# A change to a kernel

A Trainium2 kernel in Tile. Each change is traced through the code before it is run; then its result is given, and at the end why.

## The inputs

From the reference program:

~~~python
D_MODEL = 1024
BATCH = 1
SEQ = 512
DEPTH = 1
D_MIX = D_MODEL
ATTN_HEAD_DIM = 64
ATTN_HEADS = (D_MIX // 2) // ATTN_HEAD_DIM
ATTN_KV_HEADS = 2
ATTN_WIDTH = ATTN_HEADS * ATTN_HEAD_DIM
ATTN_KV_WIDTH = ATTN_KV_HEADS * ATTN_HEAD_DIM
WINDOW = 128
BLOCK = 128
ROPE_THETA = 10000.0
GLA_HEADS = 4
GLA_WIDTH = D_MIX - ATTN_WIDTH
GLA_DV = GLA_WIDTH // GLA_HEADS
GLA_DK = GLA_DV // 2
GLA_QK_WIDTH = GLA_HEADS * GLA_DK
GLA_GATE_RANK = 16
GLA_GATE_TAU = 16.0
GLA_CHUNK = 64
D_FF = 2816
PLE_DIM = 256
EPS = 1e-6
IN_SIZES = (ATTN_WIDTH, ATTN_KV_WIDTH, ATTN_KV_WIDTH,
            GLA_QK_WIDTH, GLA_QK_WIDTH, GLA_WIDTH, GLA_GATE_RANK, GLA_WIDTH)
D_IN = sum(IN_SIZES)
kernel_name = "hymba_swa_sink_gla_macaron_ple"
_drawn_inputs = setup_inputs
def setup_inputs(seed: int = 0) -> dict:
    key = jax.random.key(seed)
    ks = jax.random.split(key, 24)
    L, D, F = DEPTH, D_MODEL, D_FF
    def w(k, shape, fan_in):
        return jax.random.normal(k, shape, jnp.float32) * (fan_in ** -0.5)
    def gain(k, shape):
        return 1.0 + 0.05 * jax.random.normal(k, shape, jnp.float32)
    return {
        "x": jax.random.normal(ks[0], (BATCH, SEQ, D), jnp.float32),
        "p": jax.random.normal(ks[1], (L, BATCH, SEQ, PLE_DIM), jnp.float32),
        "ffn1_norm": gain(ks[2], (L, D)),
        "ffn1_w_gate": w(ks[3], (L, D, F), D),
        "ffn1_w_up": w(ks[4], (L, D, F), D),
        "ffn1_w_down": w(ks[5], (L, F, D), F),
        "mix_norm": gain(ks[6], (L, D)),
        "w_in": w(ks[7], (L, D, D_IN), D),
        "q_norm": gain(ks[8], (L, ATTN_HEAD_DIM)),
        "k_norm": gain(ks[9], (L, ATTN_HEAD_DIM)),
        "attn_sinks": 0.5 * jax.random.normal(ks[10], (L, ATTN_HEADS), jnp.float32),
        "gla_w_gate_up": w(ks[11], (L, GLA_GATE_RANK, GLA_QK_WIDTH), GLA_GATE_RANK),
        "gla_b_gate": 0.1 * jax.random.normal(ks[12], (L, GLA_QK_WIDTH), jnp.float32),
        "gla_out_norm": gain(ks[13], (L, GLA_DV)),
        "w_out": w(ks[14], (L, D_MIX, D), D_MIX),
        "ffn2_norm": gain(ks[15], (L, D)),
        "ffn2_w_gate": w(ks[16], (L, D, F), D),
        "ffn2_w_up": w(ks[17], (L, D, F), D),
        "ffn2_w_down": w(ks[18], (L, F, D), F),
        "ple_gate_norm": gain(ks[19], (L, D)),
        "ple_w_gate": w(ks[20], (L, D, D), D),
        "ple_w_proj": w(ks[21], (L, PLE_DIM, D), PLE_DIM),
        "ple_norm": gain(ks[22], (L, D)),
    }
def setup_inputs(seed=0):
    import zlib
    import numpy as np
    out = dict(_drawn_inputs(seed))
    spreads = {}
    factors = {'q_norm': 8.0,
     'k_norm': 8.0,
     'attn_sinks': 187.463,
     'gla_b_gate': 3.75,
     'gla_out_norm': 3.096,
     'ffn2_norm': 3.39,
     'ple_gate_norm': 20.548,
     'ple_norm': 8.035}
    for name, (base, spread) in spreads.items():
        noise = np.random.default_rng([zlib.crc32(name.encode()), seed]).standard_normal(out[name].shape)
        drawn = base * np.exp(spread * noise) if base else spread * noise
        out[name] = __import__('jax').numpy.asarray(drawn.astype(out[name].dtype))
    for name, factor in factors.items():
        out[name] = (out[name] * factor).astype(out[name].dtype)
    return out
~~~

## The kernel

This version passes the check below.

~~~python
from contextlib import ExitStack
import numpy as np
import concourse.bass as bass
from concourse import mybir
from concourse.masks import make_identity
F32 = mybir.dt.float32
F32R = mybir.dt.float32r
I32 = mybir.dt.int32
AF = mybir.ActivationFunctionType
ALU = mybir.AluOpType
AX = mybir.AxisListType
P = 128
S = 512
NT = S // P
D = 1024
KC = D // P
F = 2816
NF = F // P
EPS = 1e-6
NEG = -3.0e38
LEVELS = (64, 32, 16, 8, 4, 2, 1)
GROUPS = ((0, 8), (8, 16), (16, 22))
class Weights:
    def __init__(self, nc, rawp, ringp, ahead):
        self.nc, self.rawp, self.ringp, self.ahead = nc, rawp, ringp, ahead
        self.units, self.where, self.tiles = [], {}, {}
        self.done = self.loaded = 0
        self.raws = []
    def add(self, keys, shape, loads, views, after=None):
        for k in keys:
            self.where[k] = len(self.units)
        self.units.append((keys, shape, loads, views))
    def add_cols(self, name, w, c0, nf):
        keys = [(name, c0 // P + i) for i in range(nf)]
        src = w[:, c0:c0 + nf * P].rearrange("(k p) c -> p k c", p=P)
        self.add(keys, [P, KC, nf * P], [(slice(0, P), src)], [
            (lambda r, i=i: r[:, :, i * P:(i + 1) * P]) for i in range(nf)])
    def add_rows(self, name, w, k0, nk, c0, n, tag=None):
        src = w[k0 * P:(k0 + nk) * P, c0:c0 + n].rearrange("(k p) c -> p k c", p=P)
        keys = [(name, c0 if tag is None else tag, k0 + i) for i in range(0, nk, 2)]
        self.add(keys, [P, nk, n], [(slice(0, P), src)], [
            (lambda r, i=i: r[:, i:i + 2, :]) for i in range(0, nk, 2)])
    def load(self):
        nc = self.nc
        keys, shape, loads, views = self.units[self.loaded]
        n = shape[1] * shape[2]
        u = self.loaded
        self.loaded += 1
        raw_t = self.rawp.tile([P, 2048], F32, name=f"wraw{u}", tag="wraw")
        raw = raw_t[:, :n].rearrange("p (k c) -> p k c", k=shape[1])
        for sl, src in loads:
            d = raw
            if isinstance(sl, tuple):
                d, sl = raw[:, :, sl[1]], sl[0]
            nc.sync.dma_start(out=d[sl], in_=src)
        self.raws.append(raw)
    def split(self):
        nc = self.nc
        u = self.done
        while self.loaded <= u:
            self.load()
        keys, shape, loads, views = self.units[u]
        raw = self.raws[u]
        self.done += 1
        for i, (k, view) in enumerate(zip(keys, views)):
            v = view(raw)
            a, b = v.shape[1], v.shape[2]
            hi_t = self.ringp.tile([P, 1024], F32R, name=f"whi{u}_{i}", tag="whi")
            lo_t = self.ringp.tile([P, 1024], F32R, name=f"wlo{u}_{i}", tag="wlo")
            hi = hi_t[:, :a * b].rearrange("p (a b) -> p a b", a=a)
            lo = lo_t[:, :a * b].rearrange("p (a b) -> p a b", a=a)
            nc.scalar.copy(hi, v)
            nc.vector.tensor_sub(lo, v, hi.bitcast(F32))
            self.tiles[k] = (hi, lo)
    def get(self, key, ahead=None):
        want = min(self.where[key] + 1 + (self.ahead if ahead is None else ahead), len(self.units))
        while self.done < want:
            self.split()
        return self.tiles[key]
def hymba_kernel(tc, A, out):
    nc = tc.nc
    ctx = ExitStack()
    pool = lambda name, bufs=1, **kw: ctx.enter_context(tc.tile_pool(name=name, bufs=bufs, **kw))
    cst = pool("cst")
    xp = pool("xp")
    rawp = pool("rawp", 2)
    ringp = pool("ringp", 5)
    smp = pool("smp", 4)
    w4p = pool("w4p", 4)
    psp = pool("psp", 1, space=bass.MemoryType.PSUM)
    drp = pool("drp", 1, space=bass.MemoryType.DRAM)
    def psA(name):
        return psp.tile([P, 512], F32, name=name, tag="psA", bufs=2)
    def psT(name):
        return psp.tile([P, 512], F32, name=name, tag="psT", bufs=4)
    def psG(name):
        return psp.tile([P, 512], F32, name=name, tag="psG", bufs=2)
    def w4(name):
        return w4p.tile([P, 1024], F32, name=name, tag="w4")
    def small(name, n):
        return smp.tile([P, 16], F32, name=name, tag="sm", bufs=16)[:, :n]
    def mm(o, l, r, start, stop_, **kw):
        nc.tensor.matmul(o, lhsT=l, rhs=r, start=start, stop=stop_, **kw)
    def mm3(o, l, r, start, stop_):
        mm(o, l[0], r[0], start, False)
        mm(o, l[0], r[1], False, False)
        mm(o, l[1], r[0], False, stop_)
    idn = cst.tile([P, P], F32, name="idn")
    make_identity(nc, idn)
    nhalf = cst.tile([P, 16], F32, name="nhalf")
    nc.gpsimd.memset(nhalf, -0.5)
    def gain_tile(name):
        t = w4(f"gain_{name}")
        nc.gpsimd.dma_start(out=t, in_=A[name].partition_broadcast(P))
        return t
    hpool = ExitStack()
    hp = hpool.enter_context(tc.tile_pool(name="hp1", bufs=1, reuse_waits="tile"))
    h = [hp.tile([P, D], F32, name=f"h{t}") for t in range(NT)]
    W = Weights(nc, rawp, ringp, 4)
    def add_ffn(i):
        g, u, d = A[f"ffn{i}_w_gate"], A[f"ffn{i}_w_up"], A[f"ffn{i}_w_down"]
        for f0, f1 in GROUPS:
            for f in range(f0, f1, 2):
                W.add_cols(f"g{i}", g, f * P, 2)
                W.add_cols(f"u{i}", u, f * P, 2)
            for c0 in (0, 512):
                for f in range(f0, f1, 4):
                    W.add_rows(f"d{i}", d, f, min(4, f1 - f), c0, 512)
    W.add_rows("ple", A["ple_w_proj"], 0, 2, 0, 512)
    W.add_rows("ple", A["ple_w_proj"], 0, 2, 512, 512)
    add_ffn(1)
    win = A["w_in"]
    for k0 in (0, 4):
        ab = win[k0 * P:(k0 + 4) * P, :].rearrange("(k p) c -> p k c", p=P)
        W.add([("kvr", 0, k0), ("kvr", 0, k0 + 2)], [P, 4, 272],
              [((slice(0, P), slice(0, 256)), ab[:, :, 512:768]),
               ((slice(0, P), slice(256, 272)), ab[:, :, 1792:1808])],
              [lambda r: r[:, 0:2, :], lambda r: r[:, 2:4, :]])
    for k0 in (0, 4):
        W.add_rows("aq", win, k0, 4, 0, 512)
    W.add_cols("in", win, 768, 2)
    W.add_cols("in", win, 1024, 2)
    for k0 in (0, 4):
        W.add_rows("gv", win, k0, 4, 1280, 512)
    for k0 in (0, 4):
        W.add_rows("gog", win, k0, 4, 1808, 512)
    for c0 in (0, 512):
        wo = A["w_out"][:, c0:c0 + 512]
        W.add([("wo", c0, 0), ("wo", c0, 2)], [P, 4, 512],
              [(slice(g * 64, g * 64 + 64), wo[g * 256:(g + 1) * 256, :].rearrange("(k d) c -> d k c", d=64))
               for g in range(2)],
              [lambda r: r[:, 0:2, :], lambda r: r[:, 2:4, :]])
        W.add_rows("wo", A["w_out"], 4, 4, c0, 512)
    add_ffn(2)
    for c0 in (0, 512):
        for k0 in (0, 4):
            W.add_rows("pg", A["ple_w_gate"], k0, 4, c0, 512)
    def split_psum(hi, lo, ps):
        nc.scalar.copy(hi, ps)
        nc.vector.tensor_sub(lo, ps, hi.bitcast(F32))
    def rms_scale(ms, n, name):
        rs = small(f"rs_{name}", n)
        nc.gpsimd.tensor_tensor(rs, ms, nhalf[:, :n], op=ALU.pow)
        return rs
    def norm(t, gain, nT, name):
        nrm = w4(f"nrm_{name}{t}")
        ss = small(f"ss_{name}{t}", 2)
        for c in range(2):
            sl = slice(c * 512, c * 512 + 512)
            nc.scalar.activation(nrm[:, sl], h[t][:, sl], AF.Square, scale=1.0 / 32.0, accum_out=ss[:, c:c + 1])
        ms = small(f"ms_{name}{t}", 1)
        nc.vector.scalar_tensor_tensor(ms, ss[:, 0:1], EPS, ss[:, 1:2], ALU.add, ALU.add)
        rs = rms_scale(ms, 1, f"{name}{t}")
        nc.vector.scalar_tensor_tensor(nrm, h[t], rs, gain, ALU.mult, ALU.mult)
        for b in range(2):
            ps = psT(f"ntr_{name}{t}_{b}")
            for k in range(4):
                nc.tensor.transpose(ps[:, k * P:(k + 1) * P], nrm[:, (4 * b + k) * P:(4 * b + k + 1) * P], idn)
            psv = ps.rearrange("p (k c) -> p k c", k=4)
            dst = [x[:, 4 * b:4 * b + 4, t * P:(t + 1) * P] for x in nT]
            split_psum(dst[0], dst[1], psv)
    def norm_pair(p, name):
        return (p.tile([P, KC, S], F32R, name=f"nhi_{name}", tag="nhi"),
                p.tile([P, KC, S], F32R, name=f"nlo_{name}", tag="nlo"))
    def tokens(t):
        return slice(t * P, (t + 1) * P)
    def gemm_ts(ps, xT, t, tiles):
        n = len(tiles)
        for j, (wh, wl) in enumerate(tiles):
            for i in range(2):
                k = 2 * j + i
                mm3(ps, (xT[0][:, k, tokens(t)], xT[1][:, k, tokens(t)]), (wh[:, i, :], wl[:, i, :]),
                    k == 0, k == 2 * n - 1)
    def ffn(i, nT, p, done):
        first = True
        for f0, f1 in GROUPS:
            acts = {}
            for fa in range(f0, f1, 2):
                fs = (fa, fa + 1)
                wts = [(W.get((f"g{i}", f)), W.get((f"u{i}", f))) for f in fs]
                pss = [(psT(f"pg{i}_{f}"), psT(f"pu{i}_{f}")) for f in fs]
                halves = ((0, 256), (256, 512)) if first else ((0, 512),)
                first = False
                for a, b in halves:
                    for j in range(2):
                        for m in range(2):
                            wh, wl = wts[j][m]
                            for k in range(KC):
                                mm3(pss[j][m][:, a:b], (wh[:, k, :], wl[:, k, :]),
                                    (nT[0][:, k, a:b], nT[1][:, k, a:b]), k == 0, k == KC - 1)
                for j, f in enumerate(fs):
                    pg, pu = pss[j]
                    sg = p.tile([P, S], F32, name=f"sg{i}_{f}", tag="sg", bufs=2)
                    nc.scalar.activation(sg, pg, AF.Silu)
                    af = p.tile([P, S], F32, name=f"af{i}_{f}", tag="af", bufs=2)
                    nc.vector.tensor_mul(af, pu, sg)
                    ahi = p.tile([P, S], F32R, name=f"ahi{i}_{f}", tag="ahi", bufs=8)
                    alo = p.tile([P, S], F32R, name=f"alo{i}_{f}", tag="alo", bufs=8)
                    nc.scalar.copy(ahi, af)
                    nc.vector.tensor_sub(alo, af, ahi.bitcast(F32))
                    acts[f] = (ahi, alo)
            for c0 in (0, 512):
                tiles = [W.get((f"d{i}", c0, f)) for f in range(f0, f1, 2)]
                for t in range(NT):
                    ps = psA(f"pd{i}_{f0}_{c0}_{t}")
                    for j, (wh, wl) in enumerate(tiles):
                        for q in range(2):
                            f = f0 + 2 * j + q
                            ah, al = acts[f]
                            mm3(ps, (ah[:, tokens(t)], al[:, tokens(t)]), (wh[:, q, :], wl[:, q, :]),
                                f == f0, f == f1 - 1)
                    hs = h[t][:, c0:c0 + 512]
                    nc.vector.scalar_tensor_tensor(hs, ps, 0.5, hs, ALU.mult, ALU.add)
                    if c0 and f1 == NF:
                        done(t)
    emb_d = [drp.tile([P, D], F32, name=f"emb_d{t}") for t in range(NT)]
    nT1 = norm_pair(xp, "f1")
    with tc.tile_pool(name="plep", bufs=1, reuse_waits="tile") as plep:
        praw = plep.tile([P, NT, 256], F32, name="praw")
        nc.sync.dma_start(out=praw, in_=A["p"].rearrange("(t p) c -> p t c", p=P))
        W.load()
        nc.sync.dma_start(out=h[0], in_=A["x"][0:P, :])
        W.load()
        for t in range(1, NT):
            nc.sync.dma_start(out=h[t], in_=A["x"][t * P:(t + 1) * P, :])
        g1 = gain_tile("ffn1_norm")
        pT = (plep.tile([P, 2, S], F32R, name="pThi"), plep.tile([P, 2, S], F32R, name="pTlo"))
        for k in range(2):
            ps = psA(f"ptr{k}")
            for t in range(NT):
                nc.tensor.transpose(ps[:, tokens(t)], praw[:, t, k * P:(k + 1) * P], idn)
            split_psum(pT[0][:, k, :], pT[1][:, k, :], ps)
        wpe = [W.get(("ple", c0, 0), 0) for c0 in (0, 512)]
        for t in range(NT):
            norm(t, g1, nT1, "f1")
        eo = [plep.tile([P, D], F32, name=f"eo{t}") for t in range(NT)]
        sse = small("sse", 8)
        for c in range(2):
            sl = slice(c * 512, c * 512 + 512)
            for t in range(NT):
                ps = (psT, psA)[t % 2](f"pe{c}_{t}")
                gemm_ts(ps, pT, t, [wpe[c]])
                nc.scalar.activation(eo[t][:, sl], ps, AF.Square, scale=1.0 / 32.0,
                                     accum_out=sse[:, 2 * t + c:2 * t + c + 1])
                nc.vector.tensor_copy(eo[t][:, sl], ps)
        W.get(("u1", 0), 0)
        ple_g = gain_tile("ple_norm")
        sse = sse.rearrange("p (t c) -> p t c", c=2)
        ms = small("mse", 4)
        nc.vector.scalar_tensor_tensor(ms, sse[:, :, 0], EPS, sse[:, :, 1], ALU.add, ALU.add)
        rs = rms_scale(ms, 4, "e")
        for t in range(NT):
            nc.vector.scalar_tensor_tensor(eo[t], eo[t], rs[:, t:t + 1], ple_g, ALU.mult, ALU.mult)
            nc.gpsimd.dma_start(out=emb_d[t], in_=eo[t])
    def cload(name, shape, dtype=F32, src=None, dst=None):
        t = cst.tile(shape, dtype, name=f"c_{name}")
        nc.gpsimd.dma_start(out=t, in_=A[name] if src is None else src)
        return t
    amask = cload("amask", [P, 256])
    lmask = cload("lmask", [P, 7, 64], I32)
    tri = cload("tri", [P, P])
    wup = cst.tile([17, 256], F32, name="wup")
    nc.gpsimd.dma_start(out=wup[0:16, :], in_=A["gla_w_gate_up"])
    nc.gpsimd.dma_start(out=wup[16:17, :], in_=A["gla_b_gate"])
    sink = cload("attn_sinks", [P, 8], src=A["attn_sinks"].partition_broadcast(P))
    gdv = cload("gla_out_norm", [P, 128], src=A["gla_out_norm"].partition_broadcast(P))
    nsink = cst.tile([P, 8], F32, name="nsink")
    nc.vector.tensor_scalar_mul(nsink, sink, -1.0)
    gqk = cst.tile([P, 2, 64], F32, name="gqk")
    nc.gpsimd.dma_start(out=gqk[:, 0, :], in_=A["q_norm"].partition_broadcast(P))
    nc.gpsimd.dma_start(out=gqk[:, 1, :], in_=A["k_norm"].partition_broadcast(P))
    nc.vector.tensor_scalar_mul(gqk[:, 1, :], gqk[:, 1, :], 8.0)
    rtab = []
    for w in range(2):
        cs = cst.tile([P, NT, 64], F32, name=f"rc{w}")
        sn = cst.tile([P, NT, 64], F32, name=f"rsn{w}")
        nc.gpsimd.dma_start(out=cs, in_=A["rcos"].rearrange("(t p) c -> p t c", p=P))
        nc.gpsimd.dma_start(out=sn, in_=A["rsin"].rearrange("(t p) c -> p t c", p=P))
        gb = gqk[:, w, :]
        nc.vector.tensor_mul(cs, cs, gb.unsqueeze(1).broadcast_to([P, NT, 64]))
        for a, b in ((0, 32), (32, 0)):
            nc.vector.tensor_mul(sn[:, :, a:a + 32], sn[:, :, a:a + 32],
                                 gb[:, b:b + 32].unsqueeze(1).broadcast_to([P, NT, 32]))
        rtab.append((cs, sn))
    with tc.tile_pool(name="ffn1p", bufs=1, reuse_waits="tile") as fp:
        gm = gain_tile("mix_norm")
        nTm = norm_pair(xp, "mix")
        h_d = [drp.tile([P, D], F32, name=f"h_d{t}") for t in range(NT)]
        def after1(t):
            norm(t, gm, nTm, "mx")
            nc.sync.dma_start(out=h_d[t], in_=h[t])
        ffn(1, nT1, fp, after1)
    hpool.close()
    mx = tc.tile_pool(name="mixp", bufs=1, reuse_waits="tile")
    mp = mx.__enter__()
    araw = mp.tile([P, 4, S], F32, name="araw")
    gv = [mp.tile([P, 512], F32, name=f"gv{t}") for t in range(NT)]
    def t2(name):
        return mp.tile([P, 512], F32, name=name, tag="t2", bufs=6)
    def heads(x):
        return x.rearrange("p (a d) -> p a d", d=64)
    def head_scale(src, name):
        sq = t2(f"sq_{name}")
        nc.scalar.activation(sq, src, AF.Square)
        ss = small(f"qs_{name}", 8)
        nc.vector.reduce_sum(ss, heads(sq), AX.X)
        nc.vector.tensor_scalar_add(ss, ss, 64.0 * EPS)
        return rms_scale(ss, 8, f"q_{name}")
    def rotate(x, tab, wide, name):
        t1 = t2(f"r1_{name}")
        tt = t2(f"r2_{name}")
        cs, sn = tab
        nc.vector.tensor_mul(wide(t1, 0, 64), wide(x, 0, 64), cs(0, 64))
        nc.vector.tensor_mul(wide(tt, 0, 32), wide(x, 32, 32), sn(0, 32))
        nc.vector.tensor_mul(wide(tt, 32, 32), wide(x, 0, 32), sn(32, 32))
        nc.vector.tensor_add(t1, t1, tt)
        return t1
    kall = t2("kall")
    vr = mp.tile([P, NT, 144], F32, name="vr")
    tiles = [W.get(("kvr", 0, k)) for k in (0, 2, 4, 6)]
    for t in range(NT):
        ps = psA(f"kvr{t}")
        gemm_ts(ps[:, :272], nTm, t, tiles)
        nc.vector.tensor_copy(kall[:, tokens(t)], ps[:, 0:128])
        nc.scalar.copy(vr[:, t, :], ps[:, 128:272])
    rs = head_scale(kall, "k")
    kn = t2("kn")
    nc.vector.tensor_mul(heads(kn), heads(kall), rs.unsqueeze(2).broadcast_to([P, 8, 64]))
    kr = rotate(kn, [lambda a, n, x=x: x[:, :, a:a + n].unsqueeze(2).broadcast_to([P, NT, 2, n]) for x in rtab[1]],
                lambda x, a, n: x.rearrange("p (t h d) -> p t h d", t=NT, h=2)[:, :, :, a:a + n], "k")
    kT = mp.tile([P, S], F32, name="kT")
    ps = psT("ktr")
    for t in range(NT):
        nc.tensor.transpose(ps[:, tokens(t)], kr[:, tokens(t)], idn)
    nc.scalar.copy(kT, ps)
    glT = t2("glT")[0:17, :]
    nc.gpsimd.memset(glT, 1.0)
    ps = psG("gltr")
    for t in range(NT):
        nc.tensor.transpose(ps[0:16, tokens(t)], vr[:, t, 128:144], idn)
    nc.scalar.copy(glT[0:16, :], ps[0:16, :])
    la = w4("la")
    lb = w4("lb")
    for a in range(2):
        ps = psG(f"gx{a}")
        for b in range(2):
            mm(ps[:, b * 256:(b + 1) * 256], glT[:, tokens(2 * a + b)], wup, True, True)
        sl = slice(a * 512, a * 512 + 512)
        nc.scalar.activation(lb[:, sl], ps, AF.Abs)
        nc.scalar.activation(lb[:, sl], lb[:, sl], AF.Exp, scale=-1.0)
        nc.scalar.activation(lb[:, sl], lb[:, sl], AF.Ln, bias=1.0)
        nc.vector.scalar_tensor_tensor(la[:, sl], ps, 0.0, lb[:, sl], ALU.min, ALU.subtract)
    bT = mp.tile([P, 2, S], F32, name="bT")
    for a in range(2):
        ps = psG(f"cum{a}")
        for t in range(NT):
            mm(ps[:, tokens(t)], la[:, t * 256 + a * P:t * 256 + (a + 1) * P], tri, True, True)
        nc.scalar.copy(bT[:, a, :], ps)
    qTs = {}
    aq_tiles = [W.get(("aq", 0, k)) for k in (0, 2, 4, 6)]
    def queries(n):
        ps = psA(f"aq{n}")
        gemm_ts(ps, nTm, n, aq_tiles)
        rs = head_scale(ps, f"q{n}")
        qn = t2(f"qn{n}")
        qv = qn.rearrange("p (h g d) -> p g h d", h=4, g=2)
        src = ps.rearrange("p (g h d) -> p g h d", h=4, g=2)
        rb = rs.unsqueeze(2).broadcast_to([P, 8, 64])
        for g in range(2):
            nc.vector.tensor_mul(qv[:, g], src[:, g], rb[:, 4 * g:4 * g + 4, :])
        qr = rotate(qn, [lambda a, m, x=x: x[:, n, a:a + m].unsqueeze(1).broadcast_to([P, 8, m]) for x in rtab[0]],
                    lambda x, a, m: heads(x)[:, :, a:a + m], f"q{n}")
        ps = psT(f"qtr{n}")
        for k in range(4):
            nc.tensor.transpose(ps[:, tokens(k)], qr[:, tokens(k)], idn)
        qT = mp.tile([P, 512], F32, name=f"qT{n}", tag="qT", bufs=4)
        nc.scalar.copy(qT, ps)
        qTs[n] = qT.rearrange("p (a c) -> p a c", a=4)
    es_ = {}
    def scores(u):
        n, g = divmod(u, 2)
        gs = slice(g * 64, g * 64 + 64)
        k0 = (n - 1) * P if n else 0
        nk = 256 if n else 128
        e = mp.tile([P, 4, 256], F32, name=f"e{n}_{g}", tag="e", bufs=3)
        mxt = small(f"mx{n}_{g}", 4)
        den = small(f"den{n}_{g}", 4)
        for a in range(2):
            sc = psT(f"sc{n}_{g}_{a}").rearrange("p (a c) -> p a c", a=2)
            for b in range(2):
                mm(sc[:, b, :nk], qTs[n][gs, 2 * a + b, :], kT[gs, k0:k0 + nk], True, True)
            nc.vector.tensor_add(e[:, 2 * a:2 * a + 2, :nk], sc[:, :, :nk],
                                 amask[:, 256 - nk:].unsqueeze(1).broadcast_to([P, 2, nk]))
        nc.vector.reduce_max(mxt, e[:, :, :nk], AX.X)
        negm = small(f"nm{n}_{g}", 4)
        nc.vector.scalar_tensor_tensor(negm, mxt, -1.0, nsink[:, 4 * g:4 * g + 4], ALU.mult, ALU.min)
        es = small(f"es{n}_{g}", 4)
        nc.vector.tensor_add(es, negm, sink[:, 4 * g:4 * g + 4])
        nc.scalar.activation(es, es, AF.Exp)
        for a in range(4):
            nc.scalar.activation(e[:, a, :nk], e[:, a, :nk], AF.Exp, bias=negm[:, a:a + 1],
                                 accum_out=den[:, a:a + 1])
        nc.vector.tensor_add(den, den, es)
        rden = small(f"rd{n}_{g}", 4)
        nc.vector.reciprocal(rden, den)
        nc.vector.tensor_mul(e[:, :, :nk], e[:, :, :nk], rden.unsqueeze(2).broadcast_to([P, 4, nk]))
        es_[u] = e
    def weighted(u):
        n, g = divmod(u, 2)
        gs = slice(g * 64, g * 64 + 64)
        e = es_.pop(u)
        kbs = (0, 1) if n else (0,)
        pbs = []
        for kb in kbs:
            pt = psT(f"pt{n}_{g}_{kb}")
            for a in range(4):
                nc.tensor.transpose(pt[:, tokens(a)], e[:, a, kb * P:(kb + 1) * P], idn)
            pb = mp.tile([P, 512], F32, name=f"pb{n}_{g}_{kb}", tag="pb", bufs=4)
            (nc.scalar.copy if kb == 0 else nc.vector.tensor_copy)(pb, pt)
            pbs.append(pb)
        pv = psT(f"pv{n}_{g}")
        for kb in kbs:
            mm(pv[gs, :], vr[:, n - len(kbs) + 1 + kb, g * 64:g * 64 + 64], pbs[kb], kb == 0, kb == kbs[-1])
        nc.scalar.copy(araw[gs, :, tokens(n)], pv[gs].rearrange("p (a c) -> p a c", a=4))
    gqT = mp.tile([P, 2, S], F32, name="gqT")
    gkT = mp.tile([P, 2, S], F32, name="gkT")
    bF, qF, kF = (x.rearrange("p a s -> p (a s)") for x in (bT, gqT, gkT))
    def gla_qk(j):
        wh, wl = W.get(("in", 6 + j))
        ps = psA(f"gqk{j}")
        for k in range(KC):
            mm3(ps, (wh[:, k, :], wl[:, k, :]), (nTm[0][:, k, :], nTm[1][:, k, :]), k == 0, k == KC - 1)
        if j < 2:
            nc.scalar.activation(gqT[:, j, :], ps, AF.Copy, bias=0.0, scale=0.125)
        else:
            nc.scalar.copy(gkT[:, j - 2, :], ps)
    gv_tiles, gog_tiles, gog = [], [], []
    def gla_v(t):
        if not gv_tiles:
            gv_tiles.extend(W.get(("gv", 1280, k)) for k in (0, 2, 4, 6))
        ps = psA(f"gv_{t}")
        gemm_ts(ps, nTm, t, gv_tiles)
        nc.scalar.copy(gv[t], ps)
    def gla_gate(t):
        if not gog_tiles:
            gog_tiles.extend(W.get(("gog", 1808, k)) for k in (0, 2, 4, 6))
        ps = psA(f"gog_{t}")
        gemm_ts(ps, nTm, t, gog_tiles)
        g = mp.tile([P, 512], F32, name=f"gog{t}", tag="qT", bufs=4)
        nc.scalar.copy(g, ps)
        gog.append(g)
    Ac = [mp.tile([P, 8, 64], F32, name=f"Ac{p}") for p in range(2)]
    At = [w4(f"At{p}").rearrange("p (n c) -> p n c", c=P) for p in range(2)]
    def gla_clear():
        for p in range(2):
            nc.gpsimd.memset(Ac[p], 0.0)
            nc.gpsimd.memset(At[p][64:128, :, 0:64], 0.0)
    def gla_level(li):
        s = LEVELS[li]
        X = w4(f"X{s}")
        Xv, bv, kv, qv = (x.rearrange("p (n c) -> p n c", c=2 * s) for x in (X, bF, kF, qF))
        ref = bv[:, :, s - 1:s].broadcast_to([P, 512 // s, s])
        lo, hi = slice(0, s), slice(s, 2 * s)
        nc.vector.tensor_sub(Xv[:, :, lo], ref, bv[:, :, lo])
        nc.vector.tensor_sub(Xv[:, :, hi], bv[:, :, hi], ref)
        nc.scalar.activation(X, X, AF.Exp)
        nc.vector.tensor_mul(Xv[:, :, lo], Xv[:, :, lo], kv[:, :, lo])
        nc.vector.tensor_mul(Xv[:, :, hi], Xv[:, :, hi], qv[:, :, hi])
        for p in range(2):
            pr = slice(p * 64, p * 64 + 64)
            psv = psG(f"gr{s}_{p}").rearrange("p (n c) -> p n c", c=64)
            for n in range(8):
                if s == 64:
                    mm(psv[0:64, n, :], X[pr, n * P:n * P + 64], X[pr, n * P + 64:n * P + P], True, True)
                else:
                    for j in range(2):
                        x = X[pr, n * P + j * 64:n * P + j * 64 + 64]
                        mm(psv[j * 64:j * 64 + 64, n, :], x, x, True, True)
            if s == 64:
                nc.scalar.copy(At[p][0:64, :, 64:128], psv[0:64])
            else:
                nc.vector.copy_predicated(Ac[p], lmask[:, li - 1, :].unsqueeze(1).broadcast_to([P, 8, 64]), psv)
    def gla_diagonal():
        for p in range(2):
            pr = slice(p * 64, p * 64 + 64)
            psv = psG(f"gd_{p}").rearrange("p (n c) -> p n c", c=64)
            for n in range(8):
                for j in range(2):
                    sl = slice(n * P + j * 64, n * P + j * 64 + 64)
                    mm(psv[j * 64:j * 64 + 64, n, :], kF[pr, sl], qF[pr, sl], True, True)
            nc.vector.copy_predicated(Ac[p], lmask[:, 6, :].unsqueeze(1).broadcast_to([P, 8, 64]), psv)
    def gla_scores_out():
        for p in range(2):
            nc.scalar.copy(At[p][0:64, :, 0:64], Ac[p][0:64])
            nc.scalar.copy(At[p][64:128, :, 64:128], Ac[p][64:128])
    qb = mp.tile([P, 2, S], F32, name="qb")
    ebl = mp.tile([P, 8], F32, name="ebl")
    kdT = mp.tile([P, 3, 2, P], F32, name="kdT")
    St = [None] * NT
    def gla_decay():
        qbF = qb.rearrange("p a s -> p (a s)")
        bC = bF.rearrange("p (n c) -> p n c", c=P)
        nc.scalar.activation(qbF, bF, AF.Exp)
        nc.vector.tensor_copy(ebl, qbF.rearrange("p (n c) -> p n c", c=P)[:, :, P - 1])
        nc.vector.tensor_mul(qbF, qbF, qF)
        kd = w4("kd")
        kdC = kd.rearrange("p (n c) -> p n c", c=P)
        nc.vector.tensor_sub(kdC, bC[:, :, P - 1:P].broadcast_to([P, 8, P]), bC)
        nc.scalar.activation(kd, kd, AF.Exp)
        nc.vector.tensor_mul(kd, kd, kF)
        for c in range(3):
            ps = psG(f"kdt{c}")
            for a in range(2):
                nc.tensor.transpose(ps[:, a * P:(a + 1) * P], kdC[:, a * 4 + c, :], idn)
            nc.scalar.copy(kdT[:, c], ps[:, :256].rearrange("p (a c) -> p a c", a=2))
    def gla_state(c):
        dS = psG(f"dS{c}").rearrange("p (a c) -> p a c", c=P)
        for p in range(2):
            for a in range(2):
                hd = 2 * a + p
                mm(dS[p * 64:p * 64 + 64, a, :], kdT[:, c, a, p * 64:p * 64 + 64],
                   gv[c][:, hd * P:(hd + 1) * P], True, True)
        Sn = mp.tile([P, 2, P], F32, name=f"S{c}", tag="S", bufs=3)
        for a in range(2):
            if c == 0:
                nc.vector.tensor_copy(Sn[:, a, :], dS[:, a, :])
            else:
                nc.vector.scalar_tensor_tensor(Sn[:, a, :], St[c][:, a, :], ebl[:, a * 4 + c:a * 4 + c + 1],
                                               dS[:, a, :], ALU.mult, ALU.add)
        St[c + 1] = Sn
    ons = {}
    def gla_out(c):
        ops = [psT(f"o{c}_{p}").rearrange("p (a c) -> p a c", c=P) for p in range(2)]
        sq = t2(f"osq{c}")
        sqv = sq.rearrange("p (q a c) -> p q a c", q=2, a=2)
        for p in range(2):
            pr = slice(p * 64, p * 64 + 64)
            for a in range(2):
                hd = 2 * a + p
                mm(ops[p][:, a, :], At[p][:, a * 4 + c, :], gv[c][:, hd * P:(hd + 1) * P], True, c == 0)
                if c:
                    mm(ops[p][:, a, :], qb[pr, a, tokens(c)], St[c][pr, a, :], False, True)
            nc.scalar.activation(sqv[:, p], ops[p][:, 0:2, :], AF.Square)
        ss = small(f"oss{c}", 4)
        nc.vector.reduce_sum(ss, sq.rearrange("p (a c) -> p a c", c=P), AX.X)
        nc.vector.tensor_scalar(ss, ss, 1.0 / 128.0, EPS, ALU.mult, ALU.add)
        rs = rms_scale(ss, 4, f"o{c}")
        on = t2(f"on{c}")
        onv = on.rearrange("p (a q c) -> p q a c", q=2, a=2)
        for p in range(2):
            nc.vector.tensor_mul(onv[:, p], ops[p][:, 0:2, :],
                                 rs[:, 2 * p:2 * p + 2].unsqueeze(2).broadcast_to([P, 2, P]))
        ons[c] = on
    def gla_silu(c):
        g = gog[c]
        g4 = g.rearrange("p (a c) -> p a c", c=P)
        nc.scalar.activation(g, g, AF.Silu)
        nc.vector.tensor_mul(g4, g4, gdv.unsqueeze(1).broadcast_to([P, 4, P]))
    def gla_mix(c, mixT):
        on = ons[c]
        nc.vector.tensor_mul(on, on, gog[c])
        ps = psG(f"otr{c}")
        for k in range(4):
            nc.tensor.transpose(ps[:, tokens(k)], on[:, tokens(k)], idn)
        split_psum(mixT[0][:, 4:8, tokens(c)], mixT[1][:, 4:8, tokens(c)], ps.rearrange("p (k c) -> p k c", k=4))
    gla_clear()
    queries(0)
    queries(1)
    scores(0)
    queries(2)
    scores(1), weighted(0)
    scores(2), weighted(1)
    queries(3)
    scores(3), weighted(2)
    gla_qk(0)
    scores(4), weighted(3)
    gla_qk(1)
    scores(5), weighted(4)
    gla_qk(2)
    gla_qk(3)
    gla_decay()
    scores(6), weighted(5)
    gla_v(0)
    gla_level(0)
    scores(7), weighted(6)
    gla_v(1)
    gla_level(1)
    weighted(7)
    gla_v(2)
    gla_level(2)
    gla_v(3)
    gla_level(3)
    for c in range(3):
        gla_state(c)
    gla_gate(0)
    gla_level(4)
    gla_gate(1)
    gla_level(5)
    gla_gate(2)
    gla_level(6)
    gla_diagonal()
    gla_scores_out()
    gla_gate(3)
    mixT = norm_pair(xp, "mo")
    for c in range(NT):
        gla_silu(c)
    for t in range(NT):
        nc.scalar.copy(mixT[0][:, 0:4, tokens(t)], araw[:, :, tokens(t)])
        nc.vector.tensor_sub(mixT[1][:, 0:4, tokens(t)], araw[:, :, tokens(t)],
                             mixT[0][:, 0:4, tokens(t)].bitcast(F32))
    gla_out(0)
    gla_out(1)
    gla_mix(0, mixT)
    gla_out(2)
    gla_mix(1, mixT)
    gla_out(3)
    gla_mix(2, mixT)
    gla_mix(3, mixT)
    mx.__exit__(None, None, None)
    hp = hpool.enter_context(tc.tile_pool(name="hp2", bufs=1, reuse_waits="tile"))
    h = [hp.tile([P, D], F32, name=f"h2_{t}") for t in range(NT)]
    for t in range(NT):
        nc.gpsimd.dma_start(out=h[t], in_=h_d[t])
    with tc.tile_pool(name="ffn2p", bufs=1, reuse_waits="tile") as fp:
        g2 = gain_tile("ffn2_norm")
        nT2 = norm_pair(fp, "f2")
        for c0 in (0, 512):
            tiles = [W.get(("wo", c0, k)) for k in (0, 2, 4, 6)]
            for t in range(NT):
                ps = (psA, psT)[t // 2](f"wo{c0}_{t}")
                gemm_ts(ps, mixT, t, tiles)
                hs = h[t][:, c0:c0 + 512]
                nc.vector.tensor_add(hs, hs, ps)
                if c0:
                    norm(t, g2, nT2, "f2")
        g3 = gain_tile("ple_gate_norm")
        nT3 = norm_pair(xp, "pg")
        ffn(2, nT2, fp, lambda t: norm(t, g3, nT3, "pg"))
    with tc.tile_pool(name="outp", bufs=1, reuse_waits="tile") as op:
        emb = []
        for t in range(NT):
            e = op.tile([P, D], F32, name=f"emb{t}")
            nc.gpsimd.dma_start(out=e, in_=emb_d[t])
            emb.append(e)
        for c0 in (0, 512):
            tiles = [W.get(("pg", c0, k)) for k in (0, 2, 4, 6)]
            for t in range(NT):
                ps = psA(f"pgt{c0}_{t}")
                gemm_ts(ps, nT3, t, tiles)
                sg = op.tile([P, 512], F32, name=f"sgm{c0}_{t}", tag="sgm", bufs=3)
                nc.scalar.activation(sg, ps, AF.Sigmoid)
                nc.vector.tensor_mul(sg, sg, emb[t][:, c0:c0 + 512])
                nc.vector.tensor_add(sg, sg, h[t][:, c0:c0 + 512])
                nc.sync.dma_start(out=out[t * P:(t + 1) * P, c0:c0 + 512], in_=sg)
    hpool.close()
    ctx.close()
_INS = ["x", "p", "ffn1_norm", "ffn1_w_gate", "ffn1_w_up", "ffn1_w_down", "mix_norm", "w_in", "q_norm", "k_norm",
        "attn_sinks", "gla_w_gate_up", "gla_b_gate", "gla_out_norm", "w_out", "ffn2_norm", "ffn2_w_gate",
        "ffn2_w_up", "ffn2_w_down", "ple_gate_norm", "ple_w_gate", "ple_w_proj", "ple_norm"]
def _constants():
    f = np.float32
    inv = (f(10000.0) ** (-np.arange(0, 64, 2, dtype=f) / f(64))).astype(f)
    ang = np.arange(S, dtype=f)[:, None] * inv[None, :]
    cos, sin = np.cos(ang).astype(f), np.sin(ang).astype(f)
    i = np.arange(P)[:, None]
    j = np.arange(256)[None, :] - P
    rel = j - i
    amask = np.where((rel <= 0) & (rel > -128), 0.0, NEG).astype(f)
    lmask = np.zeros((P, 7, 64), np.int32)
    jj = (np.arange(P) % 64)[:, None]
    ii = np.arange(64)[None, :]
    for li, s in enumerate(LEVELS[1:]):
        lmask[:, li, :] = (jj // (2 * s) == ii // (2 * s)) & (jj % (2 * s) < s) & (ii % (2 * s) >= s)
    lmask[:, 6, :] = jj == ii
    tri = np.where(np.arange(P)[:, None] <= np.arange(P)[None, :], 1.0 / 16.0, 0.0).astype(f)
    return {"rcos": np.concatenate([cos, cos], 1), "rsin": np.concatenate([-sin, sin], 1),
            "amask": amask, "lmask": lmask, "tri": tri}
def build(nc, shapes, out):
    import concourse.tile as tile
    A = {}
    for name, (shape, dt) in shapes.items():
        ap = nc.dram_tensor(f"in_{name}_dram", shape, dt, kind="ExternalInput").ap()
        A[name] = ap
    with tile.TileContext(nc, schedule_with_timeline_sim=True) as tc:
        hymba_kernel(tc, A, out)
def kernel(**inputs):
    import concourse.bacc as bacc
    from concourse.bass_utils import run_bass_kernel_spmd
    nc = bacc.Bacc("TRN2", target_bir_lowering=False, num_devices=1)
    host = {}
    for name in _INS:
        a = np.ascontiguousarray(inputs[name])
        host[name] = a.reshape(a.shape[2:] if name == "p" else a.shape[1:])
    host.update(_constants())
    for k in ("gla_b_gate",):
        host[k] = host[k].reshape(1, -1)
    shapes = {k: (v.shape, mybir.dt.from_np(v.dtype)) for k, v in host.items()}
    out = nc.dram_tensor("out_0_dram", (1, S, D), F32, kind="ExternalOutput").ap()
    build(nc, shapes, out.rearrange("o s d -> (o s) d"))
    r = run_bass_kernel_spmd(nc, [{f"in_{k}_dram": v for k, v in host.items()}], core_ids=[0])
    return r.results[0]["out_0_dram"]
~~~

## The check

Each version is built for the chip and then run in the instruction-level simulator with its race detector on. The run must end, and the outputs must be finite and agree with the reference within bounds. A version can fail by a data race, a semaphore race, a deadlock, NaN or inf, wrong values, a read of memory that it has not written, or a refusal by the build. The simulator fills memory that was never written with NaN and refuses most reads of bytes that still belong to an earlier tile. Tile gives a tile its slot at its first write; tiles of one tag take their slots in the order in which the code first writes them, while other ready work may be reordered; a deadlock over slots is found when the kernel is built.

## Change 1, to the kernel above

~~~diff
--- before.py
+++ after.py
@@ -109,9 +109,9 @@
     make_identity(nc, idn)
     nhalf = cst.tile([P, 16], F32, name="nhalf")
     nc.gpsimd.memset(nhalf, -0.5)
-    def gain_tile(name):
+    def gain_tile(name, queue=nc.gpsimd):
         t = w4(f"gain_{name}")
-        nc.gpsimd.dma_start(out=t, in_=A[name].partition_broadcast(P))
+        queue.dma_start(out=t, in_=A[name].partition_broadcast(P))
         return t
     hpool = ExitStack()
     hp = hpool.enter_context(tc.tile_pool(name="hp1", bufs=1, reuse_waits="tile"))
@@ -155,12 +155,13 @@
     for c0 in (0, 512):
         for k0 in (0, 4):
             W.add_rows("pg", A["ple_w_gate"], k0, 4, c0, 512)
+    last_pow = [None]
     def split_psum(hi, lo, ps):
         nc.scalar.copy(hi, ps)
         nc.vector.tensor_sub(lo, ps, hi.bitcast(F32))
     def rms_scale(ms, n, name):
         rs = small(f"rs_{name}", n)
-        nc.gpsimd.tensor_tensor(rs, ms, nhalf[:, :n], op=ALU.pow)
+        last_pow[0] = nc.gpsimd.tensor_tensor(rs, ms, nhalf[:, :n], op=ALU.pow).ins
         return rs
     def norm(t, gain, nT, name):
         nrm = w4(f"nrm_{name}{t}")
@@ -172,6 +173,8 @@
         nc.vector.scalar_tensor_tensor(ms, ss[:, 0:1], EPS, ss[:, 1:2], ALU.add, ALU.add)
         rs = rms_scale(ms, 1, f"{name}{t}")
         nc.vector.scalar_tensor_tensor(nrm, h[t], rs, gain, ALU.mult, ALU.mult)
+        return t, nrm, nT, name
+    def norm_transpose(t, nrm, nT, name):
         for b in range(2):
             ps = psT(f"ntr_{name}{t}_{b}")
             for k in range(4):
@@ -191,7 +194,7 @@
                 k = 2 * j + i
                 mm3(ps, (xT[0][:, k, tokens(t)], xT[1][:, k, tokens(t)]), (wh[:, i, :], wl[:, i, :]),
                     k == 0, k == 2 * n - 1)
-    def ffn(i, nT, p, done):
+    def ffn(i, nT, p, done, rest=None):
         first = True
         for f0, f1 in GROUPS:
             acts = {}
@@ -200,14 +203,16 @@
                 wts = [(W.get((f"g{i}", f)), W.get((f"u{i}", f))) for f in fs]
                 pss = [(psT(f"pg{i}_{f}"), psT(f"pu{i}_{f}")) for f in fs]
                 halves = ((0, 256), (256, 512)) if first else ((0, 512),)
-                first = False
                 for a, b in halves:
+                    if first and a and rest:
+                        rest()
                     for j in range(2):
                         for m in range(2):
                             wh, wl = wts[j][m]
                             for k in range(KC):
                                 mm3(pss[j][m][:, a:b], (wh[:, k, :], wl[:, k, :]),
                                     (nT[0][:, k, a:b], nT[1][:, k, a:b]), k == 0, k == KC - 1)
+                first = False
                 for j, f in enumerate(fs):
                     pg, pu = pss[j]
                     sg = p.tile([P, S], F32, name=f"sg{i}_{f}", tag="sg", bufs=2)
@@ -241,9 +246,9 @@
         W.load()
         nc.sync.dma_start(out=h[0], in_=A["x"][0:P, :])
         W.load()
+        g1 = gain_tile("ffn1_norm", nc.sync)
         for t in range(1, NT):
             nc.sync.dma_start(out=h[t], in_=A["x"][t * P:(t + 1) * P, :])
-        g1 = gain_tile("ffn1_norm")
         pT = (plep.tile([P, 2, S], F32R, name="pThi"), plep.tile([P, 2, S], F32R, name="pTlo"))
         for k in range(2):
             ps = psA(f"ptr{k}")
@@ -252,13 +257,14 @@
             split_psum(pT[0][:, k, :], pT[1][:, k, :], ps)
         wpe = [W.get(("ple", c0, 0), 0) for c0 in (0, 512)]
         for t in range(NT):
-            norm(t, g1, nT1, "f1")
+            norm_transpose(*norm(t, g1, nT1, "f1"))
+        start_pow = last_pow[0]
         eo = [plep.tile([P, D], F32, name=f"eo{t}") for t in range(NT)]
         sse = small("sse", 8)
         for c in range(2):
             sl = slice(c * 512, c * 512 + 512)
             for t in range(NT):
-                ps = (psT, psA)[t % 2](f"pe{c}_{t}")
+                ps = (psG, psA)[t % 2](f"pe{c}_{t}")
                 gemm_ts(ps, pT, t, [wpe[c]])
                 nc.scalar.activation(eo[t][:, sl], ps, AF.Square, scale=1.0 / 32.0,
                                      accum_out=sse[:, 2 * t + c:2 * t + c + 1])
@@ -272,6 +278,8 @@
         for t in range(NT):
             nc.vector.scalar_tensor_tensor(eo[t], eo[t], rs[:, t:t + 1], ple_g, ALU.mult, ALU.mult)
             nc.gpsimd.dma_start(out=emb_d[t], in_=eo[t])
+    consts = tc.issue_after(start_pow)
+    consts.__enter__()
     def cload(name, shape, dtype=F32, src=None, dst=None):
         t = cst.tile(shape, dtype, name=f"c_{name}")
         nc.gpsimd.dma_start(out=t, in_=A[name] if src is None else src)
@@ -302,13 +310,17 @@
             nc.vector.tensor_mul(sn[:, :, a:a + 32], sn[:, :, a:a + 32],
                                  gb[:, b:b + 32].unsqueeze(1).broadcast_to([P, NT, 32]))
         rtab.append((cs, sn))
+    consts.__exit__(None, None, None)
     with tc.tile_pool(name="ffn1p", bufs=1, reuse_waits="tile") as fp:
         gm = gain_tile("mix_norm")
         nTm = norm_pair(xp, "mix")
         h_d = [drp.tile([P, D], F32, name=f"h_d{t}") for t in range(NT)]
+        pend = []
         def after1(t):
-            norm(t, gm, nTm, "mx")
+            pend.append(norm(t, gm, nTm, "mx"))
             nc.sync.dma_start(out=h_d[t], in_=h[t])
+            if t:
+                norm_transpose(*pend[t - 1])
         ffn(1, nT1, fp, after1)
     hpool.close()
     mx = tc.tile_pool(name="mixp", bufs=1, reuse_waits="tile")
@@ -339,10 +351,12 @@
     vr = mp.tile([P, NT, 144], F32, name="vr")
     tiles = [W.get(("kvr", 0, k)) for k in (0, 2, 4, 6)]
     for t in range(NT):
+        if t == NT - 1:
+            norm_transpose(*pend[t])
         ps = psA(f"kvr{t}")
         gemm_ts(ps[:, :272], nTm, t, tiles)
         nc.vector.tensor_copy(kall[:, tokens(t)], ps[:, 0:128])
-        nc.scalar.copy(vr[:, t, :], ps[:, 128:272])
+        vr_copy = nc.scalar.copy(vr[:, t, :], ps[:, 128:272])
     rs = head_scale(kall, "k")
     kn = t2("kn")
     nc.vector.tensor_mul(heads(kn), heads(kall), rs.unsqueeze(2).broadcast_to([P, 8, 64]))
@@ -361,13 +375,16 @@
     nc.scalar.copy(glT[0:16, :], ps[0:16, :])
     la = w4("la")
     lb = w4("lb")
+    with tc.issue_after(vr_copy.ins):
+        exp_set = nc.scalar.preload_act_table_set("natural_log_exp_and_others")
     for a in range(2):
         ps = psG(f"gx{a}")
         for b in range(2):
             mm(ps[:, b * 256:(b + 1) * 256], glT[:, tokens(2 * a + b)], wup, True, True)
         sl = slice(a * 512, a * 512 + 512)
         nc.scalar.activation(lb[:, sl], ps, AF.Abs)
-        nc.scalar.activation(lb[:, sl], lb[:, sl], AF.Exp, scale=-1.0)
+        with tc.issue_after(exp_set.ins):
+            nc.scalar.activation(lb[:, sl], lb[:, sl], AF.Exp, scale=-1.0)
         nc.scalar.activation(lb[:, sl], lb[:, sl], AF.Ln, bias=1.0)
         nc.vector.scalar_tensor_tensor(la[:, sl], ps, 0.0, lb[:, sl], ALU.min, ALU.subtract)
     bT = mp.tile([P, 2, S], F32, name="bT")
@@ -381,10 +398,12 @@
     def queries(n):
         ps = psA(f"aq{n}")
         gemm_ts(ps, nTm, n, aq_tiles)
-        rs = head_scale(ps, f"q{n}")
+        aq = t2(f"aq_{n}")
+        nc.scalar.copy(aq, ps)
+        rs = head_scale(aq, f"q{n}")
         qn = t2(f"qn{n}")
         qv = qn.rearrange("p (h g d) -> p g h d", h=4, g=2)
-        src = ps.rearrange("p (g h d) -> p g h d", h=4, g=2)
+        src = aq.rearrange("p (g h d) -> p g h d", h=4, g=2)
         rb = rs.unsqueeze(2).broadcast_to([P, 8, 64])
         for g in range(2):
             nc.vector.tensor_mul(qv[:, g], src[:, g], rb[:, 4 * g:4 * g + 4, :])
@@ -471,6 +490,7 @@
         gog.append(g)
     Ac = [mp.tile([P, 8, 64], F32, name=f"Ac{p}") for p in range(2)]
     At = [w4(f"At{p}").rearrange("p (n c) -> p n c", c=P) for p in range(2)]
+    last_exp = [None]
     def gla_clear():
         for p in range(2):
             nc.gpsimd.memset(Ac[p], 0.0)
@@ -483,7 +503,7 @@
         lo, hi = slice(0, s), slice(s, 2 * s)
         nc.vector.tensor_sub(Xv[:, :, lo], ref, bv[:, :, lo])
         nc.vector.tensor_sub(Xv[:, :, hi], bv[:, :, hi], ref)
-        nc.scalar.activation(X, X, AF.Exp)
+        last_exp[0] = nc.scalar.activation(X, X, AF.Exp)
         nc.vector.tensor_mul(Xv[:, :, lo], Xv[:, :, lo], kv[:, :, lo])
         nc.vector.tensor_mul(Xv[:, :, hi], Xv[:, :, hi], qv[:, :, hi])
         for p in range(2):
@@ -574,7 +594,8 @@
     def gla_silu(c):
         g = gog[c]
         g4 = g.rearrange("p (a c) -> p a c", c=P)
-        nc.scalar.activation(g, g, AF.Silu)
+        with tc.issue_after(last_exp[0].ins):
+            nc.scalar.activation(g, g, AF.Silu)
         nc.vector.tensor_mul(g4, g4, gdv.unsqueeze(1).broadcast_to([P, 4, P]))
     def gla_mix(c, mixT):
         on = ons[c]
@@ -644,6 +665,7 @@
     with tc.tile_pool(name="ffn2p", bufs=1, reuse_waits="tile") as fp:
         g2 = gain_tile("ffn2_norm")
         nT2 = norm_pair(fp, "f2")
+        pend2 = []
         for c0 in (0, 512):
             tiles = [W.get(("wo", c0, k)) for k in (0, 2, 4, 6)]
             for t in range(NT):
@@ -652,10 +674,17 @@
                 hs = h[t][:, c0:c0 + 512]
                 nc.vector.tensor_add(hs, hs, ps)
                 if c0:
-                    norm(t, g2, nT2, "f2")
+                    pend2.append(norm(t, g2, nT2, "f2"))
+                    if t:
+                        norm_transpose(*pend2[t - 1])
         g3 = gain_tile("ple_gate_norm")
         nT3 = norm_pair(xp, "pg")
-        ffn(2, nT2, fp, lambda t: norm(t, g3, nT3, "pg"))
+        pend3 = []
+        def after2(t):
+            pend3.append(norm(t, g3, nT3, "pg"))
+            if t:
+                norm_transpose(*pend3[t - 1])
+        ffn(2, nT2, fp, after2, lambda: norm_transpose(*pend2[NT - 1]))
     with tc.tile_pool(name="outp", bufs=1, reuse_waits="tile") as op:
         emb = []
         for t in range(NT):
@@ -665,6 +694,8 @@
         for c0 in (0, 512):
             tiles = [W.get(("pg", c0, k)) for k in (0, 2, 4, 6)]
             for t in range(NT):
+                if c0 == 0 and t == NT - 1:
+                    norm_transpose(*pend3[t])
                 ps = psA(f"pgt{c0}_{t}")
                 gemm_ts(ps, nT3, t, tiles)
                 sg = op.tile([P, 512], F32, name=f"sgm{c0}_{t}", tag="sgm", bufs=3)
~~~

### Trace

1. Hunks in order.
 - `gain_tile` gains a `queue` argument; tag `w4` (4 slots) is unchanged.
 - `last_pow` records the Pool instruction of `rms_scale`.
 - `norm` stops after writing `nrm` (tag `w4`) and returns `t, nrm, nT, name`. The transposes move to `norm_transpose`, which takes two `psT` tiles.
 - `ffn` gets `rest`, called between the two halves of its first pass; `first = False` moves below the loop.
 - `g1` loads on the sync queue, before h[1..3].
 - The f1 norms are transposed at once; `pe` tiles with even t move from `psT` to `psG`.
 - The constants sit inside `tc.issue_after(start_pow)`.
 - `after1` transposes t-1; token block 3 is transposed before the fourth kvr product.
 - The vr copy is named; an activation table preload is added, with order edges on the Exp.
 - `queries` copies its PSUM into a new `t2` tile `aq_{n}`.
 - `last_exp` is recorded, and the Silu is ordered after it.
 - The wo loop defers its transposes by one block, and block 3 goes to `rest` in `ffn(2, ...)`.
 - `after2` defers likewise, with block 3 transposed in the output loop.

2. PSUM budget. `psA` has 2 buffers, `psT` 4, `psG` 2, each [128, 512] fp32 = 2048 bytes = one bank. The total is 8 banks, all of PSUM. The `psT` tag therefore has exactly four live tiles.

3. `g1` on sync. `w4` tile `gain_ffn1_norm` is written by `queue.dma_start` and read by the f1 norms' `scalar_tensor_tensor`. This is a plain fp32 copy with no cast, and the Trainium skill's DMA page gives plain loads to the SP queue. The read is a tracked dependency, so it closes.

4. Start phase. `norm_transpose(*norm(...))` unpacks four values into four parameters. For each t, two `psT` tiles are written, read by `split_psum` and released. `pe` tiles use `psG` for t = 0, 2 and `psA` for t = 1, 3; each is released after its Square and `tensor_copy`, both later in code but dependent on no later `pe` tile. The reuse waits on finished readers only.

5. `issue_after(start_pow)`. `start_pow` is the Pool pow of norm f1, t=3. Does it need anything from the constant block? Its inputs are `ms`, from h[3], and `nhalf`, which is written before the block. The constant DMAs on the Pool queue come after it, so no cycle arises. The constants' readers (`amask`, `rtab`) are later still.

6. `after1`, last group of `ffn(1)`, c0 = 512. t=0 appends `nrm` 0. t=1 appends 1 and transposes 0; t=2 transposes 1; t=3 transposes 2. `w4` order: gm, n0, n1, n2, n3. n3 is the fifth tile while gm is still held; it takes n0's slot, whose last readers are the transposes at t=1. Those need `psT` slots, and the last pg/pu pair tiles are released by their Silu and `tensor_mul` before the down products that use `acts`. n3 stays held into kvr, where `norm_transpose(*pend[t])` at t=3 precedes the read of `nTm` tokens 384..511. `la` and `lb` come afterwards in `w4`. `hpool.close()` before that transpose is harmless, since `nrm` is in `w4p`, not `hp1`.

7. kvr and table edges. `exp_set` follows `vr_copy` of t=3 on ScalarE; the Exp follows `exp_set`. `vr_copy` depends on the kvr matmuls and on nothing that follows `exp_set`, so there is no loop. The body of `preload_act_table_set` is not printed.

8. `queries`. Per call the `t2` tiles are aq, sq, qn, r1, r2: five of six slots. Each is released by readers inside the same call, which require nothing from later `t2` tiles beyond the sixth slot. The copy is fp32, PSUM to SBUF on ScalarE, which is legal.

9. Silu after `last_exp`. At that point in the code `last_exp[0]` is the level-6 Exp, set before `gla_silu`. The Exp's inputs come from `bT`, not from `gog`. Closed by the code order.

10. wo loop, c0 = 512. t=0 and t=1 use `psA`; t=2 and t=3 use `psT`, read by `tensor_add` and then released. Transposes of blocks 0, 1, 2 run at t = 1, 2, 3. After the loop block 3 is untransposed, so `nT2[..][:, :, 384:512]` has no writer yet. Its writer must be `rest`.

11. `ffn(2)`, first pass: fa = 0, fs = (0, 1). `pss` holds pg2_0, pu2_0, pg2_1, pu2_1, all from `psT`. `halves` is ((0, 256), (256, 512)).
 - Trip (0, 256): the j, m loops write all four tiles, each through `pss[j][m][:, 0:256]`, reading token columns 0..255 (blocks 0 and 1, written). All four `psT` slots are now owned.
 - Trip (256, 512): `first and a and rest` is True, 256 and a lambda, so `rest()` runs `norm_transpose(*pend2[3])` before the second half's matmuls.

12. What does `norm_transpose` need? `ps = psT(f"ntr_{name}{t}_{b}")`, b = 0: a fifth `psT` tile, first written by a transpose. Is one of the four slots free? pg2_0 is read by `nc.scalar.activation(sg, pg, AF.Silu)` and pu2_0 by `tensor_mul`, and the full-width reads come after the second-half matmuls. A release waits for all of a tile's accessors, which include the matmuls into `[:, 256:512]`.

13. Can those second-half matmuls go first? They read `nT[0][:, k, 256:512]`, which includes columns 384..511. These are written only by `split_psum(dst[0], dst[1], psv)` inside the waiting `norm_transpose`. So ntr_f23_0 waits for a release of pg2_0 (or any peer), the release waits for the matmuls of 256..511, and they wait for ntr_f23_0's split. That is a closed loop.

14. Could reordering avoid it, by giving the ntr tile its slot before pu2_1's? Tiles of one tag are first written in code order, and all four pss tiles are first written in the first half, before `rest()`. Could an older `psT` tile leave a spare slot? The tag has four buffers and all four belong to pss. The previous layout had every transpose issued before `pss` was taken, so `psT` was free for them; the deferral removes that. `ffn(1)` passes no `rest`, so only the second call is hit.

15. `after2` and the output loop. The last group's pss are already released when the ntr tiles are taken, and block 3 is transposed before `gemm_ts(ps, nT3, 3, ...)`. Nothing further there.

16. Weighing. The slot cycle of steps 11 to 13 involves four `psT` banks and holds on every schedule; it should be found while the kernel is built, before any value is computed. No race or unwritten read was found ahead of it. The one unprinted item, the table preload call, carries a small chance of a build refusal. The forecast is a deadlock over `psT` slots at the first pass of `ffn(2)`.

Verdict before the run: it deadlocks (chance of passing: 3 in 100).

### Result

The version deadlocked.

~~~text
DeadlockException: Deadlock detected!
Tile wraw54_4762 (needed by I-4763, InstDMACopy from kernel.py::55) is waiting for a slot of tag 'wraw' of pool 'rawp' (bufs=2); all of that tag's slots are held by wraw52_4556, wraw53_4566.
Tile whi52_1_4562 (needed by I-4564, InstTensorCopy from kernel.py::72) is waiting for a slot of tag 'whi' of pool 'ringp' (bufs=5); all of that tag's slots are held by whi50_0_4434, whi50_1_4438, whi51_0_4444, whi51_1_4448, whi52_0_4558.
Tile ntr_f23_0_4882 (needed by I-4883, InstMatmult from kernel.py::181) is waiting for a slot of tag 'psT' of pool 'psp' (bufs=4); all of that tag's slots are held by pg2_0_4782, pg2_1_4784, pu2_0_4783, pu2_1_4785.
If the tiles on a line above must be live at the same time, raise bufs= for their tag or give some of them another tag.
  line 750, in kernel: build(nc, shapes, out.rearrange("o s d -> (o s) d"))
  line 735, in build: with tile.TileContext(nc, schedule_with_timeline_sim=True) as tc:
~~~

## Trying a fix

Steps 11 to 13 found this fault. `ntr_f23_0_4882` asks for a fifth `psT` slot while `pg2_0`, `pu2_0`, `pg2_1` and `pu2_1` hold all four. The `wraw54` and `whi52_1` lines follow from it. The transposes called by `rest` need banks outside `psT`; `psG` has two, idle since `gla_mix`.

~~~diff
--- before.py
+++ after.py
@@ -175,7 +175,7 @@
         nc.vector.scalar_tensor_tensor(nrm, h[t], rs, gain, ALU.mult, ALU.mult)
         return t, nrm, nT, name
-    def norm_transpose(t, nrm, nT, name):
+    def norm_transpose(t, nrm, nT, name, bank=psT):
         for b in range(2):
-            ps = psT(f"ntr_{name}{t}_{b}")
+            ps = bank(f"ntr_{name}{t}_{b}")
             for k in range(4):
                 nc.tensor.transpose(ps[:, k * P:(k + 1) * P], nrm[:, (4 * b + k) * P:(4 * b + k + 1) * P], idn)
@@ -685,5 +685,5 @@
             if t:
                 norm_transpose(*pend3[t - 1])
-        ffn(2, nT2, fp, after2, lambda: norm_transpose(*pend2[NT - 1]))
+        ffn(2, nT2, fp, after2, lambda: norm_transpose(*pend2[NT - 1], psG))
     with tc.tile_pool(name="outp", bufs=1, reuse_waits="tile") as op:
         emb = []
~~~

The two late transposes take the two `psG` banks, whose last tiles are released by `gla_mix`, so block 3 is split and the second-half matmuls can release the `psT` tiles and weights. PSUM stays at 8 banks. The other deferred transposes run without a half-written `pss` set and keep `psT`. A later fault that the deadlock hid, such as a race through the new order edges, is the remaining risk and looks small. Chance of passing: 90 in 100.

The patched version passed the check.

The pass confirms that block 3's transposes complete once they use `psG`, and that the remaining uses of `psT` fit in its four slots. The patch cures the fault for the check; it was not run on a chip. It keeps every deferral and gives up only the two idle `psG` banks during that pass. The run does not test the table preload or the order edges alone, and the code shows no other place to mend.

## Why change 1 failed

The first half of the deciding rule is stated with the check: tiles of one tag are first written in code order. The second half is how Tile releases a tile: its slot is free again only when all accesses of that tile are done. When a tile is requested while every slot of its tag is held, at least one holder must therefore be able to finish its accesses without work that the new tile feeds. Before the change, `norm` issued its own transposes in the wo loop, so block 3 was split before `ffn(2, ...)` took its first `pss`.

On a chip. The build stops while the instructions are being ordered, so no program exists and nothing reaches a chip.

The trace in hindsight. The forecast was right, and by the right cause: steps 11 to 13 hold and decide the case, and step 14 rightly closed the way out by reordering.

Step 7 noted that the body of `preload_act_table_set` is not printed. Step 16 left it as a small chance of refusal. The patched version keeps that call, so the build accepts it. Its pass also leaves the deferred transposes of steps 6 and 15, which keep `psT`, the `aq` copy of step 8 and the ordering edges of steps 5 and 9 without a finding in the simulator. The trace named no second fault, and the patched run showed none.

To carry over. When a change moves work that takes a pool slot into the middle of a phase, count the slots of that tag already held there, and check whether their release depends on the moved work's result.
